# A change to a kernel

A Trainium2 kernel in raw Bass. Each change is traced through the code before it is run; then its result is given, and at the end why.

## The inputs

From the reference program:

~~~python
D_MODEL = 1024
BATCH = 1
SEQ = 256
DEPTH = 2
CHUNK = 64
QBLOCK = 128
HG_HEADS = 4
HG_DK = 128
HG_DV = 128
HG_WIDTH = HG_HEADS * HG_DK
SA_HEADS = 8
SA_DH = 64
SA_WIDTH = SA_HEADS * SA_DH
SA_LATENT = 128
IDX_HEADS = 4
IDX_DIM = 64
TOPK_MAX = 256
SB_HEADS = 8
SB_DH = 64
SB_WIDTH = SB_HEADS * SB_DH
N_BRANCH = 3
BRANCH_WIDTH = 512
D_FF = 2816
N_EXPERTS = 8
TOP_K_EXPERTS = 2
D_FF_EXPERT = 2816
N_DENSE = (DEPTH + 1) // 2
N_MOE = DEPTH // 2
PLE_DIM = 256
EPS = 1e-6
IN_SPLITS = (HG_WIDTH, HG_WIDTH, HG_HEADS * HG_DV, HG_HEADS * HG_DV,
             SA_WIDTH, SA_LATENT, IDX_HEADS * IDX_DIM, IDX_DIM, IDX_HEADS,
             SB_WIDTH, SB_WIDTH, SB_WIDTH, N_BRANCH * D_MODEL)
IN_WIDTH = sum(IN_SPLITS)
kernel_name = "hybrid_hgrn2_dsa_stickbreak_moe_block"
F32 = jnp.float32
_drawn_inputs = setup_inputs
def setup_inputs(seed: int = 0) -> dict:
    key = jax.random.key(seed)
    ks = jax.random.split(key, 24)
    D = D_MODEL
    def nrm(k, shape, fan_in):
        return jax.random.normal(k, shape, F32) * (fan_in ** -0.5)
    def gain(k, shape):
        return 1.0 + 0.02 * jax.random.normal(k, shape, F32)
    return {
        "x": jax.random.normal(ks[0], (BATCH, SEQ, D), F32),
        "p": jax.random.normal(ks[1], (DEPTH, BATCH, SEQ, PLE_DIM), F32),
        "lb_param": 0.1 * jax.random.normal(ks[2], (DEPTH, HG_WIDTH), F32),
        "norm_mix": gain(ks[3], (DEPTH, D)),
        "w_in": nrm(ks[4], (DEPTH, D, IN_WIDTH), D),
        "hg_onorm": gain(ks[5], (DEPTH, HG_DV)),
        "sa_cnorm": gain(ks[6], (DEPTH, SA_LATENT)),
        "sa_wk": nrm(ks[7], (DEPTH, SA_LATENT, SA_DH), SA_LATENT),
        "sa_wv": nrm(ks[8], (DEPTH, SA_LATENT, SA_DH), SA_LATENT),
        "w_branch": nrm(ks[9], (DEPTH, N_BRANCH, BRANCH_WIDTH, D), BRANCH_WIDTH),
        "w_out": nrm(ks[10], (DEPTH, D, D), D),
        "norm_ffn": gain(ks[11], (DEPTH, D)),
        "dense_wg": nrm(ks[12], (N_DENSE, D, D_FF), D),
        "dense_wu": nrm(ks[13], (N_DENSE, D, D_FF), D),
        "dense_wd": nrm(ks[14], (N_DENSE, D_FF, D), D_FF),
        "moe_router": nrm(ks[15], (N_MOE, D, N_EXPERTS), D),
        "moe_wg": nrm(ks[16], (N_MOE, N_EXPERTS, D, D_FF_EXPERT), D),
        "moe_wu": nrm(ks[17], (N_MOE, N_EXPERTS, D, D_FF_EXPERT), D),
        "moe_wd": nrm(ks[18], (N_MOE, N_EXPERTS, D_FF_EXPERT, D), D_FF_EXPERT),
        "norm_ple": gain(ks[19], (DEPTH, D)),
        "ple_gate": nrm(ks[20], (DEPTH, D, D), D),
        "ple_proj": nrm(ks[21], (DEPTH, PLE_DIM, D), PLE_DIM),
        "norm_final": gain(ks[22], (D,)),
    }
def setup_inputs(seed=0):
    import zlib
    import numpy as np
    out = dict(_drawn_inputs(seed))
    spreads = {}
    factors = {'lb_param': 5.36,
     'hg_onorm': 3.237,
     'sa_cnorm': 3.633,
     'norm_ple': 6.096,
     'norm_final': 2.832}
    for name, (base, spread) in spreads.items():
        noise = np.random.default_rng([zlib.crc32(name.encode()), seed]).standard_normal(out[name].shape)
        drawn = base * np.exp(spread * noise) if base else spread * noise
        out[name] = __import__('jax').numpy.asarray(drawn.astype(out[name].dtype))
    for name, factor in factors.items():
        out[name] = (out[name] * factor).astype(out[name].dtype)
    return out
~~~

## The kernel

This version passes the check below. Parts that the changes do not touch are left out, as marked.

~~~python
import concourse.bass as bass
from concourse import mybir
from contextlib import ExitStack
P = 128
SEQ, D = 256, 1024
DEPTH = 2
NT = SEQ // P
KC = D // P
WIDTH = 512
HG_H, SA_H, SB_H, DH, IDX_H = 4, 8, 8, 64, 4
TOPK = 64
FF = 2816
FS = 256
NS = FF // FS
NE = 8
Q = 32
NB = (3, 2, 3, 2, 3, 2, 3, 2)
CAPS = [Q * n for n in NB]
# ... lines 19 to 30 left out
SLICES += [(COLS["gz"] + n * D + half * 512, 512) for n in BRANCHES for half in range(2)]
# ... lines 32 to 63 left out
for last in range(M0 - WR, M0):
# ... lines 65 to 70 left out
for at, m in enumerate(LOADS):
    if at < len(FREED):
        slot = FREED[at]
# ... lines 74 to 82 left out
def build(nc, x, p, lb_param, norm_mix, w_in, hg_onorm, sa_cnorm, sa_wk, sa_wv, w_branch, w_out,
# ... lines 84 to 89 left out
    with ctx:
        def sb(name, cols, dt=f32):
            return ctx.enter_context(nc.sbuf_tensor(name, [P, cols], dt))
        def sem(name):
            return ctx.enter_context(nc.semaphore(name))
        h = sb("h", NT * D)
        expert_ring = sb("expert_ring", 2 * WR * GRAN)
        ring_at = nc.sbuf_base - 4 * 2 * WR * GRAN
        whi = nc.alloc_sbuf_tensor_at("whi", [P, WR * GRAN], f32r, offset=ring_at)
        wlo = nc.alloc_sbuf_tensor_at("wlo", [P, WR * GRAN], f32r, offset=ring_at + 4 * WR * GRAN)
        ahi, alo = sb("ahi", 5120, f32r), sb("alo", 5120, f32r)
        ffT_area = nc.alloc_sbuf_tensor_at("ffT_area", [P, 2 * D], f32, offset=nc.sbuf_base - 4 * 2 * 5120)
        split_area = [nc.alloc_sbuf_tensor_at(name, [P, GRAN], f32, offset=nc.sbuf_base - 4 * first)
                      for name, first in (("split_area_hi", 2 * 5120 - 2048), ("split_area_lo", 5120 - 2048))]
# ... lines 104 to 109 stand in the diff
        masks = sb("masks", 8 * P, u8)
        router = sb("router", KC * NE)
        lbp = sb("lbp", 2 * HG_H)
        lb, oml = sb("lb", 2 * HG_H), sb("oml", 2 * HG_H)
        lbt = sb("lbt", 4 * HG_H)
        neg_half = sb("neg_half", 8)
        small = sb("small", 111)
        gains = sb("gains", 6 * KC + DEPTH)
        psel = ahi[:, 4608:4864]
        biggest, spare, order = sb("biggest", 1, i32), sb("spare", 1), sb("expert_order", NE, u32)
        ps = ctx.enter_context(nc.psum_tensor("ps", [P, 8 * 512], f32))
        def bank(b, n=512, off=0):
            return ps[:, b * 512 + off:b * 512 + off + n]
        def raw(slot):
            if slot >= FIRST_EXTRA:
                where = EXTRA[slot - FIRST_EXTRA]
                if where == "keys":
                    return arena[:, T + 1024:T + 1024 + GRAN]
                if where == "states":
                    return arena[:, T + 3072:T + 3072 + GRAN]
# ... lines 130 to 132 left out
            return arena[:, slot * GRAN:(slot + 1) * GRAN]
        WORK = RAW * GRAN
        ZHG = WORK + 6144
        T = ZHG + 4096
        def wk(off, n):
            return arena[:, off:off + n]
        def zs(i, t, n=512):
            base = WORK + (2 * i + t) * 512 if i < 5 else ZHG + (2 * (i - 5) + t) * 512
            if i >= 9:
                base = WORK + (2 * (i - 9) + t) * 512
# ... lines 143 to 148 stand in the diff
        def u_nat(t):
            return wk(ZHG + 1024 + t * D, D)
        def onorm(layer):
            return gains[:, 6 * KC + layer:6 * KC + layer + 1]
        def gain(r, c):
            o = 2 * KC * (r % 3) + KC * (r // 3) + c
            return gains[:, o:o + 1]
        ss = small[:, 0:2]
        def rstd(r, t=None):
# ... lines 158 to 190 left out
        pt_ready, pt_hi, pt_lo = sem("pT_ready"), sem("pT_hi"), sem("pT_lo")
        vt_act, vt_dve = sem("vT_act"), sem("vT_dve")
        v_nat = sem("v_natural")
        router_done, gap, gap_exp = sem("router_done"), sem("gap"), sem("gap_exp")
        sel_ready, pos_done, pos_ready, total_done = (sem("sel_ready"), sem("pos_done"), sem("pos_ready"),
                                                      sem("total_done"))
        last_combined, out_scaled = sem("last_combined"), [sem("out_scaled0"), sem("out_scaled1")]
        gate_tile0 = sem("gate_tile0")
        onehot, turned_out = sem("onehot"), sem("turned_places_out")
# ... lines 200 to 205 stand in the diff
        o_landed, o_used, o_onehot, o_gathered, o_ct = (sem("over_landed"), sem("over_used"), sem("over_onehot"),
                                                        sem("over_gathered"), sem("over_combT"))
        o_tokens, o_up, o_silu, o_ff, o_tr = (sem("over_tokens"), sem("over_up"), sem("over_silu"), sem("over_ff"),
                                              sem("over_ffT_psum"))
        over_pos = sem("over_pos")
        o_fft, o_y, o_combined, o_added = (sem("over_ffT"), sem("over_y"),
                                                   sem("over_combined"), sem("over_added"))
        def std(src, c0, n, w):
            return [(src[(c0 + 2 * i) * P:(c0 + 2 * i + 2) * P, :].rearrange("(c p) f -> p c f", p=P), 2 * i, w)
# ... lines 215 to 240 left out
        def moe_granule(e, k):
            def rows_of(a, rows, cols):
                if isinstance(e, int):
                    return a[0, e, rows, cols]
                return a[0, bass.ds(e, 1), rows, cols].rearrange("e k f -> (e k) f")
            kind, j, q = MOE_ORDER[k]
            if kind == "down":
                return [(rows_of(moe_wd, slice(j * FS + i * P, j * FS + i * P + P), slice(0, D)), "wide", i) for i in range(2)]
            a, w = moe_wg if kind == "gate" else moe_wu, WIDTHS[j]
            return [(rows_of(a, slice((2 * q + c) * P, (2 * q + c + 1) * P), slice(j * D, j * D + w)), "cut", (c, w))
# ... lines 251 to 256 left out
        def place(slot, how, w):
            r = raw(slot)
            if how == "wide":
                return r[:, w * D:(w + 1) * D]
            if how == "cut":
                return r[:, w[0] * D:w[0] * D + w[1]]
# ... lines 263 to 278 left out
        def upto(steps, layer, i):
            return layer * len(steps) + sum(s <= i for s in steps)
# ... lines 281 to 285 left out
        QT, KT, K0, K1, BETA, SCAN = T, T + 1024, T + 2048, T + 3072, T + 4096, T + 7168
        SQT, IQT, IKT, CT, KT2, VD = T, WORK, WORK + 512, T + 1792, T + 2048, T + 2304
        PB, PT0, PT1 = T + 4096, T + 7168, (T, T + 2944)
        ISC, RELU = (WORK + 5120, WORK + 5248), (WORK + 5504, WORK + 1024)
        HQ, HK, HF, HS, HACC, HCROSS, HSG, HGS = (T, T + 1024, T + 2048, T + 3072, T + 4096, T + 5120, T + 5632,
                                                  T + 6656)
        HX = (ZHG, ZHG + 1024)
        PNAT = T + 7936
        SA_PARTS = [(8, 128, 0, 0), (4, 256, 1024, 8), (4, 256, 2048, 12)]
        DSIL, DFF = T, T + 512
# ... lines 296 to 301 left out
        def turned_bank(j):
            return 4 if j == 0 else 6 + j % 2
        LOGITS, COMB, SEL, POS = T, T + 32, T + 64, T + 96
        TOP, GAP = T + 128, T + 160
        VO, FFTO = T + 3072, T + 4096
        SIL, FFN_, CPN, CSB, Y = T + 256, T + 512, T + 768, T + 1024, T + 1536
        SPREAD, YM, TURNED = T + 256, T + 6656, T + 7680
        VT = T + 5120
        XG = T + 5120
        PT = (4096, 4096)
# ... lines 312 to 317 stand in the diff
            return tokens_x(e, 4 * half, 4 * CAPS[e])
        def tile_rows(i):
            return slice(Q * i, Q * i + Q)
        def ffT(d, n=768, first=0):
            return ffT_area[:, 768 * (d % 2) + first:768 * (d % 2) + first + n]
        def rounds(e):
            return NB[e] - 1
        def round_no(e, d, n):
            return sum(PAIRS * rounds(f) for f in range(e)) + d * rounds(e) + n
        def sorting(first, n):
            return ffT_area[:, 1536 + first:1536 + first + n]
        def by_rank(first, e, t):
            return sorting(first + NE * t + RANK[e], 1)
        LAST_BANKS = (0, 1, 4, 5)
        KEYS, TOP_KEYS, SORTED, IS, PRODUCT, POS_R, ONE_R, TWO_R, SEL_R, COMB_R, CAP_R, CAP_E, COUNT = (
# ... lines 333 to 366 left out
        def _(sp):
# ... lines 368 to 394 left out
            for n in range(M0):
                if n < 2:
                    for t in range(NT):
                        o = t * D + 512 * n
# ... lines 399 to 440 left out
        def _(pool):
# ... lines 442 to 456 left out
            def build_masks():
                pool.wait_ge(pool_consts, 4)
                mf = wk(T, 8 * P)
# ... lines 460 to 470 left out
            def inverse_root(src, dst, n, over, ready, value, done):
                pool.wait_ge(ready, value)
                link(pool.tensor_scalar(src, src, 1.0 / over, EPS, ALU.mult, ALU.add))
                pool.tensor_tensor(dst, src, neg_half[:, 0:n], ALU.pow).then_inc(done, 1)
            def norm(r):
                inverse_root(ss, rstd(r), 2, D, squares, 2 * (r + 1), rstd_ready)
            def last_norm():
                before_last = 2 * 3 * DEPTH
                for t in range(NT):
                    pool.wait_ge(squares, before_last + t + 1)
                    link(pool.tensor_scalar(ss[:, t:t + 1], last_ss[:, t:t + 1], 1.0, D * EPS, ALU.mult, ALU.add))
                for t in range(NT):
                    pool.wait_ge(squares, before_last + NT + t + 1)
                    link(pool.tensor_tensor(ss[:, t:t + 1], ss[:, t:t + 1], last_ss[:, 2 + t:3 + t], ALU.add))
# ... lines 485 to 511 left out
        def _(act):
            def copy(dst, src):
                return nc.scalar.activation(dst, src, ACT.Copy)
            def split_hi(ring, src, w):
                for o, v in zip(halves(whi, ring, w), halves(src, 0, w)):
                    copy(o, v).then_inc(hi_ready, 1)
# ... lines 518 to 533 left out
            def square_of(t, out=None):
                nc.scalar.activation(squares_out[:, t * D:(t + 1) * D] if out is None else out, h[:, t * D:(t + 1) * D], ACT.Square,
                                     accum_out=ss[:, t:t + 1]).then_inc(squares, 1)
            transposed = [0]
            def hi_of_transposes(kind, half, r=None):
                for b in range(2):
# ... lines 540 to 542 left out
                    if r is None:
                        copy(ahi[:, o:o + 512], src).then_inc(at_hi, 2)
                        continue
# ... lines 546 to 549 left out
            def gate_of(layer, half):
                act.wait_ge(gemm_done, (G_PLE0 if layer == 0 else M0 + N_MOE) + 2 * half + 3)
                for t in range(NT):
                    nc.scalar.activation(wk(T + half * 1024 + t * 512, 512), bank(GATE[half] + t), ACT.Sigmoid,
# ... lines 554 to 566 left out
            def mixer(layer, i):
                if i <= 21 and i != 13 or i >= 31:
                    act.wait_ge(pe_step, layer * N_STEPS + i + 1)
                if i == 0:
                    act.wait_ge(pool_consts, 5)
                    copy(wk(QT, 1024), bank(4, 1024)).then_inc(act_step, 1)
# ... lines 573 to 576 left out
                elif i in (4, 6, 8):
# ... lines 578 to 580 left out
                    copy(wk(dst, 1024), bank(first, 1024)).then_inc(act_step, 1)
                elif i == 5:
                    copy(wk(IQT, 512), bank(4))
                    copy(wk(IKT, 256), bank(5, 256)).then_inc(act_step, 1)
                    act.wait_ge(acc_out_act, upto(ACT_OUT, layer, 2))
                    act.wait_ge(acc_out_dve, upto(DVE_OUT, layer, 2))
                    for t in range(NT):
                        nc.scalar.activation(wk(T + 8200, P), zs(2, t)[:, 0:P], ACT.Square,
# ... lines 589 to 594 left out
                elif i == 10:
                    copy(ahi[:, 2048:3072], bank(4, 1024)).then_inc(act_step, 1)
                elif i == 11:
                    copy(wk(SQT, 1024), bank(6, 1024)).then_inc(act_step, 1)
                elif i == 12:
                    copy(wk(KT2, 512), bank(6)).then_inc(act_step, 1)
                elif i == 14:
                    exps(layer, 0)
                elif i in (16, 17, 18):
                    copy(wk((PT0, PT1[0], PT1[1])[i - 16], 1024), bank((4, 6, 4)[i - 16], 1024)).then_inc(act_step, 1)
                    if i == 16:
                        exps(layer, 2)
                elif i in (19, 20):
                    copy(sa_out(ahi, i - 19), sa_sum(i - 19)).then_inc(act_step, 1)
                elif i == 21:
                    nc.scalar.activation(wk(HF, 1024), bank(4, 1024), ACT.Sigmoid).then_inc(hg_sig, 1)
                    nc.scalar.activation(wk(HK, 1024), bank(4, 1024), ACT.Sigmoid, scale=-1.0).then_inc(hg_sig, 1)
                    copy(wk(HQ, 1024), bank(6, 1024)).then_inc(act_step, 1)
                    act.wait_ge(acc_out_dve, upto(DVE_OUT, layer, 8))
                    nc.scalar.activation(wk(HGS, 1024), wk(ZHG + 3072, 1024), ACT.Sigmoid).then_inc(hg_gsig, 1)
# ... lines 615 to 618 left out
            def ffT_out(e, d, n):
                act.wait_ge(m_tr, round_no(e, d, n + 1))
                w = 384 if NB[e] == 3 or d == PAIRS - 1 else 512
                copy(ffT(d, w, 384 * n), bank(6, w)).then_inc(m_fft, 1)
# ... lines 623 to 626 left out
            for layer in range(DEPTH):
                base = layer * L1
                if layer == 0:
                    act.wait_ge(pool_consts, 2)
                    copy(lbt[:, 12:13], ident[:, 0:1])
# ... lines 632 to 687 left out
                def hi_of_p():
                    act.wait_ge(pt_ready, layer + 1)
                    copy(ahi[:, PT[layer]:PT[layer] + 512], bank(6 + layer)).then_inc(pt_hi, 1)
# ... lines 691 to 704 left out
                else:
                    act.wait_ge(h_half, h_ready(1, "out", 1))
                    square_of(0, wk(ZHG + 3072, D))
# ... lines 708 to 710 left out
                    square_of(1, wk(ZHG + 3072, D))
                if layer == 0:
                    norm_squares(h_half, h_ready(layer, "out", 1))
                if layer == 0:
                    for k, (kind, j, q) in enumerate(ORDER):
# ... lines 716 to 725 left out
                        if i is not None:
                            act.wait_ge(d_tr, i + 1)
                            o = 2048 + 512 * (i % 2)
                            copy(ahi[:, o:o + 512], bank(turned_bank(i))).then_inc(d_thi, 1)
                        convert(base + G_FF + k + WR)
                else:
# ... lines 732 to 737 left out
                        last = nc.scalar.activation(wk(GAP + 10 + 2 * i, 2), wk(GAP, 2), ACT.Sigmoid, scale=sign)
                    last.then_inc(gap_exp, 1)
                    load_gain_row(norm_final)
                    act.wait_ge(gathered, 1)
                    copy(x_half_of(0, 0), bank(6, 4 * CAPS[0])).then_inc(x_act, 1)
                    nc.scalar.activation(spare[:, :], ident[:, 0:1], ACT.Silu)
                    for e in range(NE):
                        q = e % 2
                        for k, (kind, j, part) in enumerate(MOE_ORDER):
# ... lines 747 to 752 stand in the diff
                            if kind == "down" and j in (7, 8)[0:rounds(e)]:
                                ffT_out(e, PAIRS - 1, j - 7)
                            if k == PER_E - 1:
                                if e > 0:
                                    act.wait_ge(combined, NT * e)
                                act.wait_ge(gemm_done, n + 1)
                                if NB[e] == 3:
                                    copy(wk(YM, 768)[0:96], bank(2, 768)[0:96]).then_inc(m_y, 1)
                                else:
                                    copy(wk(YM, 512), bank(2)).then_inc(m_y, 1)
                            if e == NE - 1 and PER_E - 7 <= k < PER_E - 4:
                                convert(M0 + N_MOE + k - (PER_E - 7))
# ... lines 765 to 771 stand in the diff
                                act.wait_ge(gathered, 2 * e + 3)
                                copy(x_half_of(e + 1, 0), bank(7, 4 * CAPS[e + 1])).then_inc(x_act, 1)
                    with overflow(act):
                        with act.Fori(0, 2 * NE * NS) as u:
                            act.wait_ge(o_up, u + 1)
                            nc.scalar.activation(wk(SIL, FS), bank(0, FS), ACT.Silu).then_inc(o_silu, 1)
                first = base + G_PLE0 if layer == 0 else M0 + N_MOE
                r = 3 * layer + 2
                hi_of_transposes("ple", 0, r)
                hi_of_transposes("ple", 1, r)
# ... lines 782 to 792 left out
                else:
                    for half in range(2):
                        for t in range(NT):
                            if half == 1:
                                act.wait_ge(*((gate_tile0, 1) if t == 0 else (gemm_done, first + 5)))
                                nc.scalar.activation(wk(T + 1024 + t * 512, 512), bank(GATE[1] + t), ACT.Sigmoid,
                                                     scale=rstd(3 * layer + 2, t)).then_inc(ple_gate_ready, 1)
                            act.wait_ge(h_last, 2 * half + t + 1)
                            nc.scalar.activation(squares_out[:, (2 * half + t) * 512:(2 * half + t + 1) * 512],
                                                 h[:, t * D + half * 512:t * D + half * 512 + 512], ACT.Square,
# ... lines 803 to 805 left out
            nc.scalar.activation(u_nat(1)[:, 512:D], u_nat(1)[:, 512:D], ACT.Copy, scale=rstd(3 * DEPTH, 1)).then_inc(out_scaled[1], 1)
        @block.vector
        def _(dve):
# ... lines 809 to 814 left out
            def lo_of(dst, src, hi):
                return V.tensor_tensor(dst, src, hi.bitcast(f32), ALU.subtract)
            def split_lo(ring, src, w, wait, between=None):
                for i, (o, v, a) in enumerate(zip(halves(wlo, ring, w), halves(src, 0, w), halves(whi, ring, w))):
# ... lines 819 to 821 left out
                    lo_of(o, v, a).then_inc(lo_ready, 1)
# ... lines 823 to 826 left out
            def lo_of_transposes(kind, half, r=None):
                for b in range(2):
# ... lines 829 to 831 left out
                    if r is None:
                        lo_of(alo[:, o:o + 512], src, ahi[:, o:o + 512]).then_inc(at_lo, 2)
                        continue
                    for i in range(2):
                        a = slice(o + i * SEQ, o + (i + 1) * SEQ)
# ... lines 837 to 840 left out
            def sb_scan(layer, part):
# ... lines 842 to 848 left out
                for i in range(heads):
                    last = V.tensor_tensor_scan(scan[:, i, 0:n][:, ::-1], keep[:, i * n:(i + 1) * n][:, ::-1],
                                                zero[:, 0:1].broadcast_to([P, n]), 1.0, ALU.mult, ALU.add)
# ... lines 852 to 854 left out
            def index_scores(layer, tile):
                n = P * (tile + 1)
                isc, r = wk(ISC[tile], n), wk(RELU[tile], 4 * n)
                for i in range(IDX_H):
# ... lines 859 to 862 left out
                    else:
                        link(V.scalar_tensor_tensor(out=isc, in0=ri, scalar=w, in1=isc,
                                                    op0=ALU.mult, op1=ALU.add))
# ... lines 866 to 874 left out
            def sa_logits(layer, part, first):
# ... lines 876 to 878 left out
                link(V.tensor_tensor(pb, bank(first, 1024).rearrange("p (h s) -> p h s", h=heads), bias, ALU.add))
# ... lines 880 to 901 left out
            def mixer(layer, i):
# ... lines 903 to 924 left out
                elif i == 10:
                    dve.wait_ge(act_step, upto(ACT_STEPS, layer, 10))
                    lo_of(alo[:, 2048:3072], bank(4, 1024), ahi[:, 2048:3072]).then_inc(dve_step, 1)
# ... lines 928 to 954 left out
                elif i in (19, 20):
                    dve.wait_ge(act_step, upto(ACT_STEPS, layer, i))
                    lo_of(sa_out(alo, i - 19), sa_sum(i - 19), sa_out(ahi, i - 19)).then_inc(dve_step, 1)
                    V.memset(wk(HACC if i == 19 else HS, 1024), 0.0 if i == 19 else 1.0)
                elif i == 21:
                    dve.wait_ge(lb_done, 1)
                    dve.wait_ge(pool_consts, 5)
                    for k in range(2):
                        dve.wait_ge(hg_sig, 2 * layer + k + 1)
                        for hh in range(HG_H):
                            j = layer * HG_H + hh
                            if k == 0:
                                f = wk(HF + hh * SEQ, SEQ)
                                V.tensor_scalar(f, f, oml[:, j:j + 1], lb[:, j:j + 1], ALU.mult, ALU.add)
# ... lines 969 to 974 left out
                elif i < 30:
# ... lines 976 to 984 left out
                    else:
                        m = 1 << (level - 1)
                        b = 64 // m
                        rows = 64 if m == 64 else P
                        acc = wk(HACC, 1024)[0:rows].rearrange("p (a b two m) -> p a b two m", a=8, two=2, m=m)[:, :, :, 1, :]
                        V.copy_predicated(acc, blocks(keep[0:rows], m)[:, :, 1, :].unsqueeze(1).broadcast_to([rows, 8, b, m]),
                                          bank(4 if level % 2 == 0 else 6)[0:rows].rearrange("p (a b m) -> p a b m", a=8, m=m))\
                            .then_inc(dve_step, 1)
                    if level == 0:
                        dve.wait_ge(hg_gsig, layer + 1)
                        V.tensor_tensor(wk(ZHG + 3072, 1024), wk(ZHG + 3072, 1024), wk(HGS, 1024), ALU.mult).then_inc(hg_gs, 1)
# ... lines 996 to 998 left out
                elif i == 31:
# ... lines 1000 to 1003 left out
                    link(V.tensor_tensor(wk(HGS, 1024), bank(6, 1024), wk(ZHG + 3072, 1024), ALU.mult))
# ... lines 1005 to 1010 left out
            def add_to_h(out_view, psum_view):
                return V.tensor_tensor(out_view, out_view, psum_view, ALU.add)
# ... lines 1013 to 1015 left out
            def lower_bounds():
# ... lines 1017 to 1022 left out
                link(V.tensor_tensor(lbt[:, 8:12], lbt[:, 0:4], lbt[:, 4:8], ALU.add))
# ... lines 1024 to 1027 left out
                link(V.tensor_tensor(lb[:, 4:8], lbt[:, 0:4], lbt[:, 4:8], ALU.add))
                link(V.tensor_tensor(lb[:, 4:8], lb[:, 4:8], lbt[:, 0:4], ALU.subtract))
                V.tensor_scalar(oml[:, :], lb[:, :], -1.0, 1.0, ALU.mult, ALU.add).then_inc(lb_done, 1)
            for layer in range(DEPTH):
# ... lines 1032 to 1044 left out
                for g in range(G_OUT):
# ... lines 1046 to 1052 left out
                    if g >= G_BR:
# ... lines 1054 to 1062 left out
                        if bi > 0:
                            dve.wait_ge(acc_out_dve, upto(DVE_OUT, layer, A_BR + g - G_BR))
                            m = zs(9 + half, 0, 1024)
                            add = V.tensor_tensor(m, m, gt, ALU.add)
                            if bi == 2:
                                add.then_inc(merged_ready, 1)
                            else:
                                link(add)
# ... lines 1071 to 1079 left out
                def add_out(half):
                    dve.wait_ge(gemm_done, base + G_OUT + 2 * half + 2)
                    a = A_OUT + half
                    add_to_h(h_half_of(half), bank(2 * (a % 2), 1024).rearrange("p (t f) -> p t f", t=NT)).then_inc(h_half, 1)
# ... lines 1084 to 1086 left out
                def lo_of_p():
                    dve.wait_ge(pt_hi, layer + 1)
                    a = slice(PT[layer], PT[layer] + 512)
                    lo_of(alo[:, a], bank(6 + layer), ahi[:, a]).then_inc(pt_lo, 1)
                def times_gain(half):
                    dve.wait_ge(gain_row_landed, 16)
                    dve.wait_ge(h_half, h_ready(1, "out", half))
                    V.tensor_tensor(wk(ZHG + 1024, 2 * D).rearrange("p (t f) -> p t f", t=NT)[:, :, half * 512:half * 512 + 512],
# ... lines 1095 to 1110 left out
                if layer == 0:
                    def ffT_lo(j):
                        dve.wait_ge(d_thi, j + 1)
                        o = slice(2048 + 512 * (j % 2), 2560 + 512 * (j % 2))
                        lo_of(alo[:, o], bank(turned_bank(j)), ahi[:, o]).then_inc(d_tlo, 1)
                    for k, (kind, j, q) in enumerate(ORDER):
# ... lines 1117 to 1124 left out
                        if kind == "down" and j == NS - 1:
                            for half in range(2):
# ... lines 1127 to 1130 left out
                                add_to_h(h_half_of(half), bank(DOWN[half], 1024).rearrange("p (t f) -> p t f", t=NT))\
                                    .then_inc(h_half, 1)
                        convert(base + G_FF + k + WR)
                else:
# ... lines 1135 to 1153 left out
                    for i, o in enumerate((one, two)):
                        last = V.tensor_tensor(o, slots_iota[:, 0:NE].unsqueeze(1).broadcast_to([P, NT, NE]),
                                               by_tile(GAP + 4, 2, 2)[:, :, i:i + 1].broadcast_to([P, NT, NE]), ALU.is_equal)
                    link(last)
                    V.tensor_tensor(by_tile(SEL, 8, 16), one, two, ALU.add).then_inc(sel_ready, 1)
                    dve.wait_ge(pos_done, 1)
                    link(V.tensor_copy(by_tile(POS, 8, 16), bank(1, 16).rearrange("p (t k) -> p t k", k=8)))
                    def place_by_rank(e):
                        for t in range(NT):
                            V.tensor_scalar(psel[:, t * P:(t + 1) * P], slots_iota[:, :], by_rank(POS_R, e, t),
                                            by_rank(SEL_R, e, t), ALU.is_equal, ALU.mult).then_inc(onehot, 1)
                    def place_tokens(e, done, weighted=False):
                        for t in range(NT):
                            V.tensor_scalar(psel[:, t * P:(t + 1) * P], slots_iota[:, :], col(POS + 16 * t, e),
                                            col(SEL + 16 * t, e), ALU.is_equal, ALU.mult).then_inc(done, 1)
                        for t in range(NT if weighted else 0):
                            V.tensor_scalar(wk(CPN + t * P, P), slots_iota[:, :], col(POS + 16 * t, e),
                                            col(COMB + 16 * t, e), ALU.is_equal, ALU.mult).then_inc(done, 1)
# ... lines 1172 to 1175 left out
                    def sort_experts():
# ... lines 1177 to 1190 left out
                        link(V.tensor_tensor(is_at, sorting(SORTED, NE).unsqueeze(2).broadcast_to([P, NE, NE]),
                                             slots_iota[:, 0:NE].unsqueeze(1).broadcast_to([P, NE, NE]), ALU.is_equal))
                        for dst, src in ((POS_R, by_tile(POS, 8, 16)), (ONE_R, one), (TWO_R, two)):
# ... lines 1194 to 1196 left out
                        link(V.tensor_tensor(sorting(SEL_R, 2 * NE), sorting(ONE_R, 2 * NE), sorting(TWO_R, 2 * NE), ALU.add))
                        by_expert = sorting(IS, NE * NE).rearrange("p (r e) -> p e r", e=NE)
                        link(V.tensor_tensor(product, by_expert, sorting(CAP_R, NE).unsqueeze(1).broadcast_to([P, NE, NE]), ALU.mult))
                        link(V.reduce_sum(sorting(CAP_E, NE), product, AX.X))
                        link(V.tensor_tensor(counts, counts, sorting(CAP_E, NE), ALU.subtract))
                        link(V.reduce_max(wk(GAP + 48, 1), counts, AX.X))
                        V.tensor_copy(biggest[:, :], wk(GAP + 48, 1)).then_inc(pos_ready, 1)
                    def spread_places(e):
                        for t in range(NT):
# ... lines 1206 to 1212 stand in the diff
                        if e > 0:
                            dve.wait_ge(combined, NT * e)
                        for b in range(3):
                            last = V.tensor_copy(wk(YM + 768, 256)[tile_rows(b)], bank(2, 256, 256 * b)[tile_rows(3)])
# ... lines 1217 to 1229 stand in the diff
                            def move_on(by):
                                for t in range(NT):
                                    last = V.tensor_tensor(wk(POS + 16 * t, NE), wk(POS + 16 * t, NE), by, ALU.subtract)
                                last.then_inc(over_pos, 1)
                            V.memset(sorting(COUNT, NE), float(P))
                            move_on(sorting(CAP_E, NE))
                            with dve.Fori(0, 2) as lap:
                                with dve.Fori(0, NE) as ex:
                                    e = lap * NE + ex
# ... lines 1239 to 1245 left out
                                    with dve.Fori(0, NS) as j:
# ... lines 1247 to 1251 left out
                                        V.tensor_tensor(wk(Y, 1024), wk(Y, 1024), bank(2, 1024), ALU.add).then_inc(o_y, 1)
                                        dve.wait_ge(o_y, e * NS + j + 1)
                                    for t in range(NT):
                                        dve.wait_ge(o_combined, e * 2 + t + 1)
                                        add_to_h(h[:, t * D:(t + 1) * D], bank(6, 1024)).then_inc(o_added, 1)
                                    dve.wait_ge(o_added, e * 2 + 2)
                                move_on(sorting(COUNT, NE))
                        V.memset(wk(GAP, 1), 0.0).then_inc(h_half, 2)
                    place_tokens(0, onehot)
                    dve.wait_ge(gathered, 2)
                    V.tensor_copy(x_half_of(0, 1), bank(7, 4 * CAPS[0])).then_inc(x_dve, 1)
                    dve.wait_ge(total_done, 1)
                    sort_experts()
                    for e in range(NE):
# ... lines 1266 to 1273 stand in the diff
                                V.tensor_tensor(ff[:, 0:row(e)], sil[:, 0:row(e)], bank(4, row(e)), ALU.mult).then_inc(m_ff, 1)
                            if e == NE - 1 and PER_E - 7 <= k < PER_E - 4:
                                convert(M0 + N_MOE + k - (PER_E - 7))
                            if e == NE - 1 and k == PER_E - 1:
                                add_last_expert()
                            if kind == "down" and j == 1 and e + 1 < NE:
                                dve.wait_ge(gathered, 2 * (e + 1))
                                place_by_rank(e + 1)
                            if kind == "down" and j == 2 and e == 0:
# ... lines 1283 to 1287 left out
                                link(V.tensor_tensor(by_tile(COMB, 8, 16), one, two, ALU.add))
# ... lines 1289 to 1292 left out
                                link(V.tensor_tensor(sorting(COMB_R, 2 * NE), sorting(ONE_R, 2 * NE), sorting(TWO_R, 2 * NE), ALU.add))
# ... lines 1294 to 1302 left out
                            if k == PER_E - 1 and NB[e] == 3:
# ... lines 1304 to 1310 left out
                def gated(half, t=None):
# ... lines 1312 to 1314 left out
                    link(V.tensor_tensor(wk(T + o, n), wk(T + o, n), bank(PROJ[half] + (t or 0), n), ALU.mult))
                    if t is None:
                        return add_to_h(h_half_of(half), wk(T + o, n).rearrange("p (t f) -> p t f", t=NT))
                    return add_to_h(h[:, t * D + half * 512:t * D + half * 512 + 512], wk(T + o, n))
# ... lines 1319 to 1325 left out
                else:
                    convert(first + 2 + WR)
                    dve.wait_ge(gain_row_landed, 32)
                    for half in range(2):
                        for t in range(NT):
                            gated(half, t).then_inc(h_last, 1)
                            dve.wait_ge(h_last, 2 * half + t + 1)
                            o = slice(half * 512, half * 512 + 512)
                            V.scalar_tensor_tensor(out=u_nat(t)[:, o], in0=h[:, t * D + half * 512:t * D + half * 512 + 512],
                                                   scalar=float(D ** 0.5), in1=gain_row[:, o], op0=ALU.mult, op1=ALU.mult)\
# ... lines 1336 to 1342 left out
        def _(pe):
            TE = nc.tensor
            def three(o, a_col, w_off, n, start, stop):
                sa, sw = slice(a_col, a_col + P), slice(w_off, w_off + n)
# ... lines 1347 to 1367 left out
            def wide_granule(n, ring, a_base, outs, a_pitch, first, last, between=None):
                for c in range(2):
# ... lines 1370 to 1372 left out
                    for t, pair in enumerate(outs):
                        for half, o in enumerate(pair):
                            ins = three(o, a_base + c * a_pitch + t * P, ring * GRAN + c * D + half * 512, 512,
                                        first and c == 0, last and c == 1)
                ins.then_inc(gemm_done, 1)
            def by_half(n, ring, a_base, half, outs, first, last, a_pitch=SEQ):
                for c in range(2):
                    split_ready(n, c)
                    for t, o in enumerate(outs):
                        ins = three(o, a_base + c * a_pitch + t * P, ring * GRAN + c * D + half * 512, 512,
# ... lines 1383 to 1397 left out
            def transpose_h(kind, half):
                transpose_half(kind, half, lambda c, t: h[:, t * D + c * P:t * D + (c + 1) * P])
# ... lines 1400 to 1407 left out
            def head_rows(i):
                return slice(DH * (i % 2), DH * (i % 2) + DH)
# ... lines 1410 to 1431 left out
            def mixer(layer, i):
# ... lines 1433 to 1549 left out
                elif i < 30:
# ... lines 1551 to 1555 left out
                    rows = P // n if m < 64 else 64
                    for k in range(8):
                        xs = wk(HX[level % 2] + k * P, P)
                        for g in range(n):
                            own = slice(rows * g, rows * g + rows)
                            odd = blocks(xs[:, own] if m < 64 else xs, m)[:, :, 1, :]
                            w = rows // 2 if m < 64 else 64
# ... lines 1563 to 1588 left out
            rows = 6 * KC + DEPTH
# ... lines 1590 to 1596 left out
            TE.transpose(bank(4, rows, 64), gain_rows[0:rows, :], ident[0:rows, 0:rows]).then_inc(gains_turned, 1)
            for layer in range(DEPTH):
# ... lines 1599 to 1684 left out
                else:
# ... lines 1686 to 1717 left out
                            last = TE.transpose(bank(5, P, t * P), wk(CPN + t * P, P), ident[:, :])
                            if t == 0:
                                last.then_inc(begun, 1)
                        last.then_inc(done, 1)
                    def turn_places(e):
                        n = 96 if NB[e] == 3 else P
                        for t in range(NT):
                            last = TE.transpose(bank(7, P, t * P)[0:n], wk(SPREAD + t * P, n), ident[:, :])
                        last.then_inc(turned, 1)
# ... lines 1727 to 1734 stand in the diff
                        def one(i, b, o, at, n, start):
                            return TE.matmul(o[tile_rows(i)], tokens(b), weights[:, at:at + n], start=start, stop=stop,
                                             skip_group_check=True)
                        if NB[e] == 2:
                            for i in range(4):
                                last = one(i, i % 2, bank(first, long), i // 2 * long, long, start)
                            return last
                        for b in range(3):
                            one(b, b, bank(first, long), 0, long, start)
# ... lines 1744 to 1748 left out
                    def up_granule(e, n, part, first, width):
                        pe.wait_ge(*landed_when(n))
                        for c in range(2):
                            x = tokens_x(e, 2 * part + c, CAPS[e])
                            last = narrow_products(e, first, lambda b: x[:, b * Q:b * Q + Q], raw_of(n)[:, c * D:c * D + width],
                                                   width, part == 0 and c == 0, part == 3 and c == 1)
                        last.then_inc(gemm_done, 1)
                    def ffT_block(e, j, c, b):
                        at, whole = 2 * (j % 4) + c, 4 if j < 8 else 3
                        if NB[e] == 2:
                            col = P * (at % whole) + 64 * (at // whole) + Q * b
                        else:
                            col = P * at + Q * b if at < 6 else P * (2 * b + at - 6) + 3 * Q
                        return ffT(j // 4, Q, col)
                    def down_granule(e, n, j):
                        pe.wait_ge(*landed_when(n))
                        for c in range(2):
                            last = narrow_products(e, 2, lambda b: ffT_block(e, j, c, b), raw_of(n)[:, c * D:c * D + D], D,
# ... lines 1767 to 1773 left out
                    def transpose_ff(e, d, round):
# ... lines 1775 to 1781 left out
                        if NB[e] == 2:
# ... lines 1783 to 1801 left out
                        gather_rank(0, half, 6 + half)
                    for e in range(NE):
                        q = e % 2
                        for k, (kind, j, part) in enumerate(MOE_ORDER):
                            n = M0 + e * PER_E + k
                            if kind != "down":
                                if kind == "gate" and j == 0 and part in (0, 2):
                                    pe.wait_ge((x_act, x_dve)[part // 2], e + 1)
                                if kind == "gate" and part == 0 and j > 0:
                                    pe.wait_ge(m_silu, e * PAIRS + j)
# ... lines 1812 to 1823 stand in the diff
                                if kind == "gate" and part < rounds(e) and j > 0:
                                    transpose_ff(e, j - 1, part)
                                continue
                            d = j // 4
                            pe.wait_ge(m_fft, round_no(e, d, 1 if j == 8 else rounds(e)))
                            if j == 0 and e > 0:
                                pe.wait_ge(added, NT * e)
                            down_granule(e, n, j)
                            if j in (6, 7)[0:rounds(e)]:
                                transpose_ff(e, PAIRS - 1, j - 6)
# ... lines 1834 to 1836 left out
                            if j == 6 and e == NE - 1:
                                pe.wait_ge(turned_out, NE)
                                turn_p()
                            if j in (6, 7) and e + 1 < NE:
                                if j == 6:
                                    pe.wait_ge(onehot, 2 * e + 4)
                                    pe.wait_ge(turned_out, e + 1)
# ... lines 1844 to 1846 left out
                    pe.wait_ge(m_y, NE)
                    combine(NE - 1, 0, LAST_BANKS[0:2])
                    combine(NE - 1, 1, LAST_BANKS[2:4]).then_inc(last_combined, 1)
                    with overflow(pe):
                        with pe.Fori(0, 2) as lap, pe.Fori(0, NE) as ex:
# ... lines 1852 to 1861 left out
                            with pe.Fori(0, NS) as j:
# ... lines 1863 to 1881 left out
                                for half in range(2):
                                    for c in range(2):
                                        last = TE.matmul(bank(2 + half), wk(FFTO + c * P, P),
                                                         over[:, c * D + half * 512:c * D + half * 512 + 512],
# ... lines 1886 to 1905 left out
                for i, (half, q) in enumerate(PLE_ORDER[1:]):
                    n = first + 1 + i
                    if layer == 1 and half == 1:
# ... lines 1909 to 1919 left out
                        continue
# ... lines 1921 to 1931 left out
def kernel(**inputs):
# ... lines 1933 to 1942 left out
    args.append(nc.dram_tensor("out_h", (1, SEQ, D), _mybir.dt.float32, kind="ExternalOutput").ap())
# ... lines 1944 to 1946 left out
~~~

## The check

Each version is built for the chip and then run in the instruction-level simulator with its race detector on. The run must end, and the outputs must be finite and agree with the reference within bounds. A version can fail by a data race, a semaphore race, a deadlock, NaN or inf, wrong values, a read of memory that it has not written, or a refusal by the build. The simulator fills memory that was never written with NaN and refuses most reads of bytes that still belong to an earlier tile. The race detector takes semaphore waits and drains, with what follows from them, as order. Queue order serves between TensorE's matmuls and transposes, except in the row-tile case below; on another engine it does not order a compute instruction's write after an earlier compute instruction's read, whatever the distance. It also counts as data races, when nothing orders them, two engines on one PSUM bank and 32-partition quadrant, reads included; two matmuls from different row tiles of one tiling mode into one bank and quadrant; and two Pool instructions in which different Q7 cores both read or both write the same 16 partitions, the cores being counted from each operand's start partition. A wait on an engine's compute instruction covers its earlier compute instructions. Most reads of SBUF or PSUM bytes last written under another tensor's name are refused, padding included.

## Change 1, to the kernel above

~~~diff
--- before.py
+++ after.py
@@ -104,6 +104,7 @@
         ff_area = nc.alloc_sbuf_tensor_at("ff_area", [P, 2 * 768], f32, offset=nc.sbuf_base - 4 * 5120)
         ARENA = RAW * GRAN + 18688
         arena = sb("arena", ARENA)
+        arena_at = nc.sbuf_base - 4 * ARENA
         ident, later, ones = sb("ident", P), sb("later", P), sb("ones", P)
         cnorm, wk2, wv2 = sb("cnorm", P), sb("wk2", P), sb("wv2", P)
         slots_iota = sb("slots_iota", P)
@@ -143,6 +144,8 @@
             return arena[:, base:base + n]
         def gate(i):
             return arena[:, WORK + 1024 * i:WORK + 1024 * i + 1024]
+        y_hi, y_lo, places = [nc.alloc_sbuf_tensor_at(name, [P, n], f32r, offset=arena_at + 4 * first)
+                              for name, n, first in (("y_hi", D, ZHG + 3072), ("y_lo", D, T + 6656), ("places", NT * P, T + 7680))]
         gain_row = wk(ZHG, D)
         gain_rows = wk(ZHG, P)
         squares_out = wk(T + 5120, NT * D)
@@ -200,6 +203,7 @@
         gathered, x_act, x_dve = sem("gathered"), sem("x_out_act"), sem("x_out_dve")
         m_silu, m_ff, m_tr, m_fft = sem("moe_silu"), sem("moe_ff"), sem("moe_ffT_psum"), sem("moe_ffT")
         m_y, m_y_moved, order_ready = sem("moe_y"), sem("moe_y_moved"), sem("order_ready")
+        y_hi_ready, y_lo_ready = sem("y_hi_ready"), sem("y_lo_ready")
         spread, turned, combined, added = (sem("spread_places"), sem("places_turned"), sem("expert_combined"),
                                            sem("expert_added"))
         stored = sem("stored")
@@ -312,6 +316,8 @@
         sil, ff = ff_area[:, 0:768], ff_area[:, 768:1536]
         def row(e):
             return 768 if NB[e] == 3 else 512
+        def y_shape(e):
+            return (slice(0, 96), D) if NB[e] == 3 else (slice(0, P), 512)
         def tokens_x(e, chunk, n):
             return wk(XG + (e % 2) * 768 + chunk * CAPS[e], n)
         def x_half_of(e, half):
@@ -747,6 +753,12 @@
                             n = M0 + e * PER_E + k
                             if kind == "gate" and part < rounds(e) and j > 0:
                                 ffT_out(e, j - 1, part)
+                            if e > 0 and k == 1:
+                                act.wait_ge(m_y, e)
+                                if NB[e - 1] == 3:
+                                    act.wait_ge(m_y_moved, sum(n == 3 for n in NB[:e]))
+                                rows, n_y = y_shape(e - 1)
+                                copy(y_hi[rows, 0:n_y], wk(YM, n_y)[rows]).then_inc(y_hi_ready, 1)
                             if kind == "gate" and part == 3:
                                 act.wait_ge(gemm_done, n + 1)
                                 nc.scalar.activation(sil[:, 0:row(e)], bank(0, row(e)), ACT.Silu).then_inc(m_silu, 1)
@@ -765,7 +777,7 @@
                             if kind == "down" and j == 4:
                                 act.wait_ge(turned, e + 1)
                                 rows = slice(0, 96 if NB[e] == 3 else P)
-                                copy(wk(TURNED, NT * P)[rows], bank(7, NT * P)[rows]).then_inc(turned_out, 1)
+                                copy(places[rows, 0:NT * P], bank(7, NT * P)[rows]).then_inc(turned_out, 1)
                             if kind == "down" and j == 6 and e == NE - 1:
                                 hi_of_p()
                             if kind == "down" and j == 6 and e + 1 < NE:
@@ -1206,7 +1218,7 @@
                             n, times = (96, 1) if NB[e] == 3 else (64, 2)
                             last = V.tensor_scalar(wk(SPREAD + t * P, n * times).rearrange("p (i s) -> p i s", i=times),
                                                    slots_iota[:, 0:n].unsqueeze(1).broadcast_to([P, times, n]),
-                                                   by_rank(POS_R, e, t), by_rank(COMB_R, e, t), ALU.is_equal, ALU.mult)
+                                                   by_rank(POS_R, e, t), by_rank(SEL_R, e, t), ALU.is_equal, ALU.mult)
                         last.then_inc(spread, 1)
                     def move_fourth(e, n):
                         dve.wait_ge(gemm_done, n + 1)
@@ -1217,13 +1229,21 @@
                         last.then_inc(m_y_moved, 1)
                     def add_expert(e, t):
                         dve.wait_ge(combined, NT * e + t + 1)
-                        add_to_h(h[:, t * D:(t + 1) * D], bank(2, 1024)).then_inc(added, 1)
+                        view = h[:, t * D:(t + 1) * D]
+                        V.scalar_tensor_tensor(out=view, in0=bank(2, 1024), scalar=by_rank(COMB_R, e, t), in1=view,
+                                               op0=ALU.mult, op1=ALU.add).then_inc(added, 1)
                         dve.wait_ge(added, NT * e + t + 1)
+                    def low_part(e):
+                        dve.wait_ge(y_hi_ready, e + 1)
+                        rows, n_y = y_shape(e)
+                        lo_of(y_lo[rows, 0:n_y], wk(YM, n_y)[rows], y_hi[rows, 0:n_y]).then_inc(y_lo_ready, 1)
                     def add_last_expert():
                         dve.wait_ge(last_combined, 1)
                         for half in range(2):
                             for t in range(NT):
-                                last = add_to_h(h[:, t * D + half * 512:t * D + half * 512 + 512], bank(LAST_BANKS[2 * t + half]))
+                                view = h[:, t * D + half * 512:t * D + half * 512 + 512]
+                                last = V.scalar_tensor_tensor(out=view, in0=bank(LAST_BANKS[2 * t + half]),
+                                                              scalar=by_rank(COMB_R, NE - 1, t), in1=view, op0=ALU.mult, op1=ALU.add)
                             last.then_inc(added, 1)
                         dve.wait_ge(added, NT * NE)
                         with overflow(dve):
@@ -1266,8 +1286,10 @@
                         q = e % 2
                         for k, (kind, j, part) in enumerate(MOE_ORDER):
                             n = M0 + e * PER_E + k
-                            if e > 0 and k in (2, 5):
-                                add_expert(e - 1, k // 3)
+                            if e > 0 and k == 1:
+                                low_part(e - 1)
+                            if e > 0 and k in (4, 8):
+                                add_expert(e - 1, k // 8)
                             if kind == "up" and part == 3:
                                 dve.wait_ge(m_silu, e * PAIRS + j + 1)
                                 dve.wait_ge(gemm_done, n + 1)
@@ -1727,8 +1749,13 @@
                     def combine(e, t, banks):
                         for half in range(2):
                             rows = slice(0, 96) if NB[e] == 3 else slice(64 * half, 64 * half + 64)
-                            y = wk(YM + 512 * half, 512) if NB[e] == 3 else wk(YM, 512)
-                            last = TE.matmul(bank(banks[half]), wk(TURNED + t * P, P)[rows], y[rows], start=True, stop=True)
+                            at = places[rows, t * P:(t + 1) * P]
+                            cols = slice(512 * half, 512 * half + 512) if NB[e] == 3 else slice(0, 512)
+                            if e == NE - 1:
+                                last = TE.matmul(bank(banks[half]), at.bitcast(f32), wk(YM, 512)[rows], start=True, stop=True)
+                                continue
+                            TE.matmul(bank(banks[half]), at, y_hi[rows, cols], start=True, stop=False)
+                            last = TE.matmul(bank(banks[half]), at, y_lo[rows, cols], start=False, stop=True)
                         return last
                     def narrow_products(e, first, tokens, weights, width, start, stop):
                         long, short = width // 2, width // 4
@@ -1812,12 +1839,10 @@
                                 if kind == "up" and part == 0 and e == 0 and j == 0:
                                     pe.wait_ge(pos_ready, 1)
                                 up_granule(e, n, part, 0 if kind == "gate" else 4, WIDTHS[j])
-                                if e > 0 and k in (1, 4):
-                                    t = k // 3
+                                if e > 0 and k in (3, 7):
+                                    t = k // 7
                                     if t == 0:
-                                        pe.wait_ge(m_y, e)
-                                        if NB[e - 1] == 3:
-                                            pe.wait_ge(m_y_moved, sum(n == 3 for n in NB[:e]))
+                                        pe.wait_ge(y_lo_ready, e)
                                     else:
                                         pe.wait_ge(added, NT * (e - 1) + 1)
                                     combine(e - 1, t, (2, 3)).then_inc(combined, 1)
~~~

### Trace

1. The hunks, in order.
- `arena_at`: byte address of `arena`.
- New float32r tensors `y_hi` (1024 columns at ZHG+3072), `y_lo` (1024 at T+6656) and `places` (256 at T+7680), all aliases inside `arena`.
- New semaphores `y_hi_ready` and `y_lo_ready`.
- `y_shape(e)`: rows 0:96 with 1024 columns when NB[e] is 3, otherwise rows 0:128 with 512 columns.
- ScalarE at k == 1: copies `wk(YM, n_y)` into `y_hi` after `m_y` and `m_y_moved`.
- ScalarE at down j == 4: the copy of bank 7 now goes to `places`.
- `spread_places`: multiplies by SEL_R instead of COMB_R.
- `add_expert` and `add_last_expert`: `scalar_tensor_tensor` with the COMB_R scalar, banks 2-3 and LAST_BANKS. New `low_part` writes `y_lo`.
- VectorE loop: `low_part` at k == 1, adds move from k 2, 5 to k 4, 8.
- `combine`: two accumulating matmuls a half, and the last expert uses `at.bitcast(f32)`.
- TensorE loop: combines move from k 1, 4 to k 3, 7. The first waits on `y_lo_ready` instead of `m_y` and `m_y_moved`.

2. Addresses. `sb` has just allocated `arena`, so `nc.sbuf_base - 4 * ARENA` is its first byte. T = ZHG + 4096 and ZHG = WORK + 6144, so T = WORK + 10240. The arena ends at WORK + 18688 = T + 8448. `y_hi` covers ZHG+3072 up to T. `y_lo` covers T+6656 up to T+7680, and `places` covers T+7680 up to T+7936. All three lie inside the arena at multiples of 4 bytes, and no space is added.

3. What `y_lo` overlays. `SPREAD, YM, TURNED = T + 256, T + 6656, T + 7680`. So `y_lo` is byte for byte `wk(YM, 1024)`, and `places` is the old TURNED. `lo_of(y_lo[rows, 0:n_y], wk(YM, n_y)[rows], y_hi[rows, 0:n_y])` is therefore in place: it reads under the name `arena` and writes under the name `y_lo`. Input and output coincide exactly, element for element, with both SBUF inputs starting at partition 0.

4. Are the bytes that `low_part` reads last written under `arena`?
- Expert 0 (NB 3): ScalarE writes `wk(YM, 768)[0:96]`, and `move_fourth` writes `wk(YM + 768, 256)` on rows 0:32, 32:64, 64:96. Together that is rows 0:96 and 1024 columns, which matches `y_shape(0)`. `low_part(0)` then renames that block to `y_lo`.
- Expert 1 (NB 2): `copy(wk(YM, 512), bank(2))` rewrites rows 0:128, columns 0:512 under `arena`, and only those are read.
- Expert 2: rows 0:96 and all 1024 columns are rewritten under `arena` before the read.
- Expert 7 (NB 2): it gets no `low_part`, and `combine` reads `wk(YM, 512)[rows]` after `pe.wait_ge(m_y, NE)`, freshly written under `arena`.

The matmuls read `y_hi[rows, cols]` and `y_lo[rows, cols]`: rows 0:96 with columns 0:512 and 512:1024, or rows 0:64 and 64:128 with columns 0:512. Each lies within what was written under that name.

5. `places`. ScalarE writes `places[rows, 0:256]` with rows 0:96 or 0:128, and `combine` reads the same rows under `places`, through a bitcast for expert 7. Is the read ordered after the write? During expert e, at down j == 6, TensorE runs `pe.wait_ge(turned_out, e + 1)`, or `turned_out, NE` for e = 7, and the combines of e follow. Is the next write ordered after the reads? The write for e+1 follows `act.wait_ge(turned, e + 2)`, and `turned` is raised by a TensorE transpose. The call of `turn_places` is left out. The Trainium skill, "PSUM — Partial Sum Buffer", states that matmuls start and complete in program order, so a transpose issued in the down phase covers the combines at k = 3 and k = 7.

6. Is `y_hi` free when ScalarE writes it? Its bytes held `square_of(1, wk(ZHG + 3072, D))`, an earlier ScalarE output counted on `squares`. Later writes must follow the reads of the previous expert. For e = 2, k = 1, the write of expert 1's high part overwrites what `combine(0, t)` and `low_part(0)` read. At k == PER_E-1 of expert 1 ScalarE has passed `act.wait_ge(combined, NT * e)` = 2, both combines of expert 0. Those followed `pe.wait_ge(y_lo_ready, 1)`, which covers `low_part(0)`. Afterwards `u_nat(t)` covers ZHG+1024 up to ZHG+3072 and `gain_row` covers ZHG up to ZHG+1024, so neither touches `y_hi`. Readers of these arena ranges in the omitted lines cannot be traced.

7. The removed waits. `m_y` and `m_y_moved` moved from TensorE to ScalarE. The chain for e = 1 is: `m_y` ≥ 1 and `m_y_moved` ≥ 1, then the copy, `y_hi_ready` = 1, `low_part(0)`, `y_lo_ready` = 1, and `pe.wait_ge(y_lo_ready, 1)`. For e = 3 the `m_y_moved` value is sum over NB[:3] = 2, and for e = 7 it is 4, as in the removed line. This chain also orders the combine's writes to banks 2-3 after the ScalarE and VectorE reads of the down result. The in-place write of `y_lo` follows ScalarE's read of YM through `y_hi_ready`. The next YM writes wait on `combined` ≥ NT*e on both engines. Each new semaphore has one incrementing engine and rises to 7.

8. Bank traffic and progress with the moved trips. `k // 7` gives t = 0 at k = 3 and t = 1 at k = 7, and `k // 8` gives 0 at k = 4 and 1 at k = 8. The definition of MOE_ORDER is left out. With j == 0 holding gate parts 0-3 and `"up" and part == 0 ... j == 0` following, k = 3 and k = 7 are non-down granules.
- TensorE k = 3: combine t = 0, `combined` = 2(e-1)+1.
- VectorE k = 4: `add_expert(e-1, 0)` waits for that value and raises `added` to 2(e-1)+1.
- TensorE k = 7: after `up_granule` raises `gemm_done`, it waits for that `added`, then rewrites banks 2-3.
- VectorE k = 7 waits for `m_silu` and `gemm_done` n+1, neither of which depends on that TensorE wait, and k = 8 adds t = 1.
- TensorE's first down granule waits on `added` ≥ NT*e.

The ScalarE and VectorE work at k = 1 depends only on the end of expert e-1, and no cycle forms.

9. Row tiles. For NB 2, half 0 uses rows 0:64 into `banks[0]` and half 1 uses rows 64:128 into `banks[1]`, so the row tiles write different banks. The hi and lo pair shares one row tile, with `start=True` on the first only. Both operands are float32r, written as float32r by ScalarE and VectorE.

10. Values. `places` now holds 0 or 1, exact in float32r. After the combine, PSUM partitions are tokens, and `by_rank(COMB_R, e, t)` is one value per token partition, so h + comb × (hi + lo) equals the former sum. A token not placed gets zero from the matmul. COMB_R is written by a `link(...)` at e = 0, down j == 2, before the first add at e = 1. The new instruction has one PSUM input and SBUF operands at partition 0. Successive adds wait on `added`, and the four last adds write disjoint parts of `h`.

11. Weighing. No step reached a fault. The riskiest new access is the in-place renaming of YM to `y_lo`. It is closed by the rewrite under `arena` at k == PER_E-1, behind `act.wait_ge(combined, NT * e)`, and by `dve.wait_ge(y_hi_ready, e + 1)`. What remains lies in unseen lines: a later read of these ranges under `arena`. The forecast is a pass.

Verdict before the run: it passes the check (chance of passing: 77 in 100).

### Result

The version passed the check. It also gave the right result on a Trainium2 chip.

## Why change 1 passed

A near version was refused for a read of bytes last written under another tensor's name:

~~~text
RuntimeError: Attempt to read data for sbuf tensor arena (id: 16) accessed memory that's potentially conflicting with
  - places_57 (line 147, 
~~~

From that version to this one:

~~~diff
--- before.py
+++ after.py
@@ -1750,9 +1750,9 @@
                         for half in range(2):
                             rows = slice(0, 96) if NB[e] == 3 else slice(64 * half, 64 * half + 64)
+                            at = places[rows, t * P:(t + 1) * P]
                             cols = slice(512 * half, 512 * half + 512) if NB[e] == 3 else slice(0, 512)
                             if e == NE - 1:
-                                last = TE.matmul(bank(banks[half]), wk(TURNED + t * P, P)[rows], wk(YM, 512)[rows], start=True, stop=True)
+                                last = TE.matmul(bank(banks[half]), at.bitcast(f32), wk(YM, 512)[rows], start=True, stop=True)
                                 continue
-                            at = places[rows, t * P:(t + 1) * P]
                             TE.matmul(bank(banks[half]), at, y_hi[rows, cols], start=True, stop=False)
                             last = TE.matmul(bank(banks[half]), at, y_lo[rows, cols], start=False, stop=True)
~~~

The change gives the bytes at `T + 7680` a second name. `TURNED = T + 7680` inside `arena` and the new tensor `places` start at the same byte, and in the expert loop ScalarE now writes them only as `copy(places[rows, 0:NT * P], bank(7, NT * P)[rows])`. The deciding rule is the check's own: most reads of bytes last written under another tensor's name are refused, this matmul's among them. Every reader in `combine` must therefore use `places`.

The last expert is the easiest place to miss. It skips the hi and lo split and keeps one float32 matmul on `wk(YM, 512)[rows]`. The near version left its stationary operand as `wk(TURNED + t * P, P)[rows]`, a read under `arena`, and the message names that pair: a read of `arena` conflicting with `places_57`. Moving `at = places[rows, t * P:(t + 1) * P]` above `if e == NE - 1` and passing `at.bitcast(f32)` reads the same bytes under the writer's name, after `pe.wait_ge(turned_out, NE)`.

The kernel before the change had the same `wk(TURNED ...)` read, safe there because ScalarE wrote `wk(TURNED, NT * P)` under `arena`. The alias `y_lo` over `YM` holds because YM is rewritten under `arena` at `k == PER_E - 1` before it is read. The near version on a chip: not run.

The trace in hindsight. Step 5 decided it: `places` is written and read under one name, "through a bitcast for expert 7", which is the line the near version lacked. Step 11 ranked the renaming of YM to `y_lo` as riskiest, whereas the near run broke at `places`. Steps 5, 6 and 8 rested on left-out lines: the call of `turn_places`, later readers of the aliased ranges, and `MOE_ORDER`. The pass settles all three for these inputs: the reuse of `places` is ordered, no executed read under `arena` met bytes named `y_hi`, `y_lo` or `places`, and the combines at k = 3 and 7 ran.

To carry over. When a change aliases part of a buffer as a new tensor and moves the write to the new name, list every reader of those bytes, special-case branches such as the last loop trip included, and check that each reads under the name of the last writer, with a bitcast where the dtype differs.
